# FFN weight residuals and residual-stream adds moved to accumulating GpSimd DMAs, with SBUF pools resized

A Trainium2 kernel in Tile, reviewed for correctness before it was run.

## The reference

~~~python
import jax, jax.numpy as jnp
from jax import lax
import numpy as np
D_MODEL = 2048
BATCH = 1
SEQ = 256
DEPTH = 1
HEAD_DIM = 128
N_ATT_HEADS = D_MODEL // (2 * HEAD_DIM)
N_RET_HEADS = D_MODEL // (2 * HEAD_DIM)
D_ATT = N_ATT_HEADS * HEAD_DIM
D_RET = N_RET_HEADS * HEAD_DIM
D_MIX = D_ATT + D_RET
D_IN_PROJ = 3 * D_ATT + 4 * D_RET
DILATED_PATTERNS = ((128, 1), (512, 4), (2048, 16))
RET_CHUNK = 128
D_FF = -(-(8 * D_MODEL) // (3 * 256)) * 256
EPS = 1e-6
kernel_name = 'hybrid_dilated_attn_retention_block'
def rmsnorm(x, w):
    xf = x.astype(jnp.float32)
    xf = xf * lax.rsqrt(jnp.mean(xf * xf, axis=-1, keepdims=True) + EPS)
    return (xf * w.astype(jnp.float32)).astype(x.dtype)
def alibi_slopes(n_heads):
    return jnp.exp2(-8.0 * jnp.arange(1, n_heads + 1, dtype=jnp.float32) / n_heads)
def dilated_window_partial(q, k, v, slopes, window, dilation):
    B, H, S, Dh = q.shape
    half = window // (2 * dilation)
    blk = half
    L = S // dilation
    nb = -(-L // blk)
    Lp = nb * blk
    def to_sub(t):
        return t.reshape(B, H, L, dilation, Dh).transpose(0, 1, 3, 2, 4)
    qb = jnp.pad(to_sub(q), ((0, 0), (0, 0), (0, 0), (0, Lp - L), (0, 0)))
    qb = qb.reshape(B, H, dilation, nb, blk, Dh)
    def key_windows(t):
        tp = jnp.pad(to_sub(t), ((0, 0), (0, 0), (0, 0), (blk, Lp - L + blk), (0, 0)))
        tb = tp.reshape(B, H, dilation, nb + 2, blk, Dh)
        return jnp.concatenate([tb[:, :, :, :-2], tb[:, :, :, 1:-1], tb[:, :, :, 2:]], axis=4)
    kw = key_windows(k)
    vw = key_windows(v)
    s = jnp.einsum('bhrnqd,bhrnkd->bhrnqk', qb, kw) * (Dh ** -0.5)
    lq = jnp.arange(nb)[:, None] * blk + jnp.arange(blk)[None, :]
    lk = jnp.arange(nb)[:, None] * blk - blk + jnp.arange(3 * blk)[None, :]
    dist = jnp.abs(lq[:, :, None] - lk[:, None, :])
    valid = (dist <= half) & (lk[:, None, :] >= 0) & (lk[:, None, :] < L)
    bias = -slopes[:, None, None, None, None] * (dilation * dist).astype(jnp.float32)
    s = jnp.where(valid, s + bias, -jnp.inf)
    m = jnp.max(s, axis=-1)
    p = jnp.exp(s - m[..., None])
    den = jnp.sum(p, axis=-1)
    num = jnp.einsum('bhrnqk,bhrnkd->bhrnqd', p, vw)
    num = num.reshape(B, H, dilation, Lp, Dh)[:, :, :, :L].transpose(0, 1, 3, 2, 4).reshape(B, H, S, Dh)
    m = m.reshape(B, H, dilation, Lp)[..., :L].transpose(0, 1, 3, 2).reshape(B, H, S)
    den = den.reshape(B, H, dilation, Lp)[..., :L].transpose(0, 1, 3, 2).reshape(B, H, S)
    return num, m, den
def dilated_mixture_attention(q, k, v, slopes):
    q, k, v = (t.astype(jnp.float32) for t in (q, k, v))
    parts = [dilated_window_partial(q, k, v, slopes, w, d) for (w, d) in DILATED_PATTERNS]
    m_all = jnp.max(jnp.stack([p[1] for p in parts], axis=0), axis=0)
    num = 0.0
    den = 0.0
    for (n_i, m_i, d_i) in parts:
        w_i = jnp.exp(m_i - m_all)
        num = num + w_i[..., None] * n_i
        den = den + w_i * d_i
    return num / den[..., None]
def retention_direction(q, k, v, log_gamma, strict):
    B, H, S, Dh = q.shape
    C = RET_CHUNK
    nc = S // C
    idx = jnp.arange(C, dtype=jnp.float32)
    rel = idx[:, None] - idx[None, :]
    inside = (rel > 0) if strict else (rel >= 0)
    decay_mask = jnp.where(inside, jnp.exp(log_gamma[:, None, None] * jnp.maximum(rel, 0.0)), 0.0)
    q_dec = jnp.exp(log_gamma[:, None] * (idx + 1.0))[..., None]
    k_dec = jnp.exp(log_gamma[:, None] * (C - 1.0 - idx))[..., None]
    chunk_dec = jnp.exp(log_gamma * C)[:, None, None]
    def to_chunks(t):
        return t.reshape(B, H, nc, C, Dh).transpose(2, 0, 1, 3, 4)
    def step(state, qkv):
        qc, kc, vc = qkv
        inner = jnp.einsum('bhid,bhjd->bhij', qc, kc) * decay_mask
        o = jnp.einsum('bhij,bhjd->bhid', inner, vc) + jnp.einsum('bhid,bhde->bhie', qc * q_dec, state)
        state = state * chunk_dec + jnp.einsum('bhjd,bhje->bhde', kc * k_dec, vc)
        return state, o
    state0 = jnp.zeros((B, H, Dh, Dh), jnp.float32)
    _, o = lax.scan(step, state0, (to_chunks(q), to_chunks(k), to_chunks(v)))
    return o.transpose(1, 2, 0, 3, 4).reshape(B, H, S, Dh)
def bidirectional_retention(q, k, v, decay_fwd, decay_bwd):
    q, k, v = (t.astype(jnp.float32) for t in (q, k, v))
    q = q * (q.shape[-1] ** -0.5)
    lg_f = -jnp.exp(decay_fwd.astype(jnp.float32))
    lg_b = -jnp.exp(decay_bwd.astype(jnp.float32))
    o_f = retention_direction(q, k, v, lg_f, strict=False)
    flip = lambda t: jnp.flip(t, axis=2)
    o_b = flip(retention_direction(flip(q), flip(k), flip(v), lg_b, strict=True))
    return o_f + o_b
def setup_inputs(seed: int = 0) -> dict:
    key = jax.random.key(seed)
    ks = jax.random.split(key, 16)
    f32 = jnp.float32
    nrm = lambda k, shape, scale: jax.random.normal(k, shape, f32) * scale
    gain = lambda k, shape: 1.0 + 0.01 * jax.random.normal(k, shape, f32)
    base = np.log(-np.log(1.0 - 2.0 ** (-5.0 - np.arange(N_RET_HEADS)))).astype(np.float32)
    base = jnp.asarray(base)[None, :]
    return {
        'x': jax.random.normal(ks[0], (BATCH, SEQ, D_MODEL), f32),
        'norm_mix_w': gain(ks[1], (DEPTH, D_MODEL)),
        'w_in': nrm(ks[2], (DEPTH, D_MODEL, D_IN_PROJ), D_MODEL ** -0.5),
        'ret_decay_fwd': base + 0.05 * jax.random.normal(ks[3], (DEPTH, N_RET_HEADS), f32),
        'ret_decay_bwd': base + 0.05 * jax.random.normal(ks[4], (DEPTH, N_RET_HEADS), f32),
        'ret_norm_w': gain(ks[5], (DEPTH, D_RET)),
        'w_out': nrm(ks[6], (DEPTH, D_MIX, D_MODEL), D_MIX ** -0.5),
        'norm_ffn_w': gain(ks[7], (DEPTH, D_MODEL)),
        'w_gate': nrm(ks[8], (DEPTH, D_MODEL, D_FF), D_MODEL ** -0.5),
        'w_up': nrm(ks[9], (DEPTH, D_MODEL, D_FF), D_MODEL ** -0.5),
        'w_down': nrm(ks[10], (DEPTH, D_FF, D_MODEL), D_FF ** -0.5),
        'norm_final_w': gain(ks[11], (D_MODEL,)),
    }
def reference(x, norm_mix_w, w_in, ret_decay_fwd, ret_decay_bwd, ret_norm_w, w_out,
              norm_ffn_w, w_gate, w_up, w_down, norm_final_w):
    B, S, _ = x.shape
    slopes = alibi_slopes(N_ATT_HEADS)
    splits = [D_ATT, 2 * D_ATT, 3 * D_ATT, 3 * D_ATT + D_RET, 3 * D_ATT + 2 * D_RET, 3 * D_ATT + 3 * D_RET]
    def heads(t):
        return t.reshape(B, S, -1, HEAD_DIM).transpose(0, 2, 1, 3)
    def merge(t):
        return t.transpose(0, 2, 1, 3).reshape(B, S, -1)
    h = x
    for layer in range(DEPTH):
        n = rmsnorm(h, norm_mix_w[layer])
        proj = n @ w_in[layer]
        q_a, k_a, v_a, q_r, k_r, v_r, g_r = jnp.split(proj, splits, axis=-1)
        attn = dilated_mixture_attention(heads(q_a), heads(k_a), heads(v_a), slopes)
        ret = bidirectional_retention(heads(q_r), heads(k_r), heads(v_r),
                                      ret_decay_fwd[layer], ret_decay_bwd[layer])
        ret = ret * lax.rsqrt(jnp.mean(ret * ret, axis=-1, keepdims=True) + EPS)
        ret = merge(ret) * ret_norm_w[layer].astype(jnp.float32)
        ret = ret * jax.nn.silu(g_r.astype(jnp.float32))
        mixed = jnp.concatenate([merge(attn), ret], axis=-1).astype(x.dtype)
        h = h + mixed @ w_out[layer]
        n2 = rmsnorm(h, norm_ffn_w[layer])
        h = h + (jax.nn.silu(n2 @ w_gate[layer]) * (n2 @ w_up[layer])) @ w_down[layer]
    return rmsnorm(h, norm_final_w)
_drawn_inputs = setup_inputs
def setup_inputs(seed=0):
    import zlib
    import numpy as np
    out = dict(_drawn_inputs(seed))
    spreads = {}
    factors = {'norm_mix_w': 5.845, 'ret_norm_w': 8.0, 'norm_ffn_w': 8.0, 'norm_final_w': 5.812}
    for name, (base, spread) in spreads.items():
        noise = np.random.default_rng([zlib.crc32(name.encode()), seed]).standard_normal(out[name].shape)
        drawn = base * np.exp(spread * noise) if base else spread * noise
        out[name] = __import__('jax').numpy.asarray(drawn.astype(out[name].dtype))
    for name, factor in factors.items():
        out[name] = (out[name] * factor).astype(out[name].dtype)
    return out
~~~

## The kernel before

This version passed the check below.

~~~python
import math
from contextlib import ExitStack
import concourse.bass as bass
import concourse.tile as tile
from concourse import mybir
from concourse._compat import with_exitstack
from concourse.masks import make_identity
F32 = mybir.dt.float32
F32R = mybir.dt.float32r
AF = mybir.ActivationFunctionType
ALU = mybir.AluOpType
AX = mybir.AxisListType
P = 128
D = 2048
S = 256
DH = 128
NH = 8
FF = 5632
EPS = 1e-6
KT = D // P
CB = 256
PK = 8
SCALE = DH ** -0.5
NEG = -1e30
FH = FF // 2
KH = FH // P
def pieces_of(n_k):
    return [(k, min(PK, n_k - k)) for k in range(0, n_k, PK)]
@with_exitstack
def encoder_layer(ctx: ExitStack, tc: tile.TileContext, xT, gains, gain_l, decay, tab, w_qk, w_in, w_out, w_gu, w_dn, yT, y_l):
    nc = tc.nc
    const = ctx.enter_context(tc.tile_pool(name="const", bufs=1))
    rawp = ctx.enter_context(tc.tile_pool(name="rawp", bufs=3))
    wsp = ctx.enter_context(tc.tile_pool(name="wsp", bufs=5))
    actp = ctx.enter_context(tc.tile_pool(name="actp", bufs=22))
    resp = ctx.enter_context(tc.tile_pool(name="resp", bufs=8))
    tmp = ctx.enter_context(tc.tile_pool(name="tmp", bufs=10))
    acc = ctx.enter_context(tc.tile_pool(name="acc", bufs=3, space=bass.MemoryType.PSUM))
    psm = ctx.enter_context(tc.tile_pool(name="psm", bufs=2, space=bass.MemoryType.PSUM))
    def atile(name):
        return actp.tile([P, 2, 2, S], F32R, tag="act", name=name)
    def ttile(name):
        return tmp.tile([P, 2, S], F32, tag="tmp", name=name)
    def ps2(name):
        return acc.tile([P, 2, 2 * S], F32, tag="acc", name=name)
    def ps1(name):
        return psm.tile([P, 2 * S], F32, tag="psm", name=name)
    def split(dst, src, eng=None):
        nc.scalar.activation(dst[:, :, 0, :], src, AF.Copy)
        (eng or nc.vector).tensor_tensor(dst[:, :, 1, :], src, dst[:, :, 0, :].bitcast(F32), op=ALU.subtract)
    def bc(r):
        return r.unsqueeze(1).to_broadcast([P, 2, S])
    def wtile(name):
        return wsp.tile([P, 4, 2, CB], F32R, tag="ws", name=name)
    def load_piece(src, n, name, to=wtile, step=4):
        raw = rawp.tile([P, PK, CB], F32, tag="raw", name=f"raw_{name}")
        nc.sync.dma_start(raw[:, :n, :], src)
        out = []
        for k0 in range(0, n, step):
            m = min(step, n - k0)
            ws = to(f"ws_{name}_{k0}")
            nc.scalar.activation(ws[:, :m, 0, :], raw[:, k0:k0 + m, :], AF.Copy)
            nc.vector.tensor_tensor(
                ws[:, :m, 1, :], raw[:, k0:k0 + m, :], ws[:, :m, 0, :].bitcast(F32), op=ALU.subtract
            )
            out += [(ws, j) for j in range(m)]
        return out
    def mm_feature(ps, ws, a, first, last, begun=False):
        t, j = ws
        for f in range(2):
            start = first and not (begun and f == 0)
            nc.tensor.matmul(ps[:, f, :], t[:, j, 0, f * P:(f + 1) * P], a, start=start, stop=False)
            nc.tensor.matmul(ps[:, f, S:], t[:, j, 1, f * P:(f + 1) * P], a[:, 0, :], start=False, stop=last)
    def mm_token(ps, ws, a, first, last):
        t, j = ws
        for f in range(2):
            nc.tensor.matmul(ps[:, f, :], a[:, 0, f * P:(f + 1) * P], t[:, j, :, :], start=first, stop=False)
            nc.tensor.matmul(ps[:, f, CB:], a[:, 1, f * P:(f + 1) * P], t[:, j, 0, :], start=False, stop=last)
    def project(dram, a_tiles, name, by=mm_feature, ps=None, k=0, steps=()):
        ps = ps2(f"ps_{name}") if ps is None else ps
        steps = dict(steps)
        for src, n in dram:
            for ws in load_piece(src, n, f"{name}_{k}"):
                by(ps, ws, a_tiles[k], k == 0, k == len(a_tiles) - 1)
                k += 1
                if k in steps:
                    steps[k]()
        return ps
    def add_parts(out, ps, name, scale=None):
        c = ttile(f"c_{name}")
        nc.scalar.activation(c, ps[:, :, S:], AF.Copy)
        nc.vector.tensor_tensor(out, ps[:, :, :S], c, op=ALU.add)
    nw = const.tile([P, 3 * KT + NH], F32, name="nw")
    nc.scalar.dma_start(nw, gains)
    zero = const.tile([P, 2 * S], F32R, name="zero")
    nc.gpsimd.memset(zero.bitcast(F32), 0.0)
    ident = const.tile([P, P], F32, name="ident")
    make_identity(nc, ident)
    mean_d = const.tile([P, 1], F32, name="mean_d")
    nc.gpsimd.memset(mean_d, 1.0 / D)
    mean_h = const.tile([P, 1], F32, name="mean_h")
    nc.gpsimd.memset(mean_h, 1.0 / DH)
    mhalf = const.tile([P, 4], F32, name="mhalf")
    nc.gpsimd.memset(mhalf, -0.5)
    def rsqrt_cols(sq, mean, n, name):
        pm = ps1(f"pm_{name}")
        for i in range(n):
            nc.tensor.matmul(pm[:, i:i + 1], sq[:, i * P:(i + 1) * P], mean, start=True, stop=True)
        ms = tmp.tile([P, 4], F32, tag="ms", name=f"ms_{name}", bufs=2)
        nc.vector.tensor_scalar(ms[:, :n], pm[:, :n], EPS, None, op0=ALU.add)
        col = const.tile([P, n], F32, name=f"col_{name}")
        nc.gpsimd.tensor_tensor(col, ms[:, :n], mhalf[:, :n], op=ALU.pow)
        return col
    def on_rows(col, n, name):
        pr = ps1(f"pr_{name}")
        for i in range(n):
            nc.tensor.transpose(pr[:, i * P:(i + 1) * P], col[:, i:i + 1].to_broadcast([P, P]), ident)
        return pr[:, :n * P]
    def norm_cols(sq2, name):
        sq = tmp.tile([P, S], F32, tag="sq1", name=f"sq1_{name}", bufs=1)
        nc.gpsimd.tensor_tensor(sq, sq2[:, 0, :], sq2[:, 1, :], op=ALU.add)
        return rsqrt_cols(sq, mean_d, 2, name)
    def norm_rows(col, name):
        rr = const.tile([P, S], F32, name=f"rr_{name}")
        nc.vector.tensor_copy(rr, on_rows(col, 2, name))
        return rr
    def weigh_split(dst, src, w):
        for f in range(2):
            nc.scalar.activation(dst[:, f, 0, :], src[:, f, :], AF.Copy, scale=w[:, f:f + 1])
            nc.vector.scalar_tensor_tensor(
                dst[:, f, 1, :], src[:, f, :], w[:, f:f + 1], dst[:, f, 0, :].bitcast(F32),
                op0=ALU.mult, op1=ALU.subtract,
            )
    def sum_squares(accum, src, first, name):
        if first:
            nc.gpsimd.tensor_tensor(accum, src, src, op=ALU.mult)
        else:
            q = ttile(f"sq_{name}")
            nc.gpsimd.tensor_tensor(q, src, src, op=ALU.mult)
            nc.gpsimd.tensor_tensor(accum, accum, q, op=ALU.add)
    def block(w, b, n_k):
        return [(w[b][:, k * CB:(k + n) * CB].rearrange("p (k c) -> p k c", c=CB), n) for k, n in pieces_of(n_k)]
    xt, n1 = [], []
    sq_x = const.tile([P, 2, S], F32, tag="sq", name="sq_x")
    firsts = [ps2(f"ps_first{i}") for i in range(2)]
    for i in range(8):
        nc.tensor.matmul(firsts[0][:, 0, :], zero[:, :P], zero, start=i == 0, stop=False)
    raw = None
    for c in range(KT // 2):
        t = resp.tile([P, 2, S], F32, tag="res", name=f"x_{c}")
        nc.sync.dma_start(t, xT[c])
        xt.append(t)
        if c % 2 == 0:
            raw = rawp.tile([P, PK, CB], F32, tag="raw", name=f"raw_first{c}")
        half = raw[:, c % 2 * 4:c % 2 * 4 + 4, :]
        src = w_qk[c].rearrange("p (k c) -> p k c", c=CB)
        step = 4 if c else 2
        for k in range(0, 4, step):
            nc.sync.dma_start(half[:, k:k + step], src[:, k:k + step])
        a = atile(f"n1_{c}")
        if c == 0:
            nc.scalar.activation(a[:, 0, 0, :1], zero[:, :1].bitcast(F32), AF.Copy)
        weigh_split(a, t, nw[:, 2 * c:2 * c + 2])
        n1 += [a[:, f] for f in range(2)]
        ws = wtile(f"ws_first{c}")
        for k in range(0, 4, step):
            w, r = ws[:, k:k + step], half[:, k:k + step]
            nc.scalar.activation(w[:, :, 0, :], r, AF.Copy)
            nc.vector.tensor_tensor(w[:, :, 1, :], r, w[:, :, 0, :].bitcast(F32), op=ALU.subtract)
        for i in range(2):
            for f in range(2):
                mm_feature(firsts[i], (ws, 2 * i + f), n1[2 * c + f], c + f == 0, 2 * c + f == KT - 1, i == 0)
        sum_squares(sq_x, t, c == 0, f"x{c}")
    tabs = const.tile([P, 4, 2, S], F32, name="tabs")
    dist, lnc, ahead, behind = (tabs[:, i] for i in range(4))
    dec = const.tile([P, 2 * NH], F32, name="dec")
    gl = const.tile([P, CB], F32, name="gl")
    rates = const.tile([P, 2 * NH], F32, name="rates")
    r1 = []
    def load_tables():
        nc.sync.dma_start(tabs, tab)
        nc.sync.dma_start(dec, decay.partition_broadcast(P))
        nc.sync.dma_start(gl, gain_l.partition_broadcast(P))
        nc.scalar.activation(rates, dec, AF.Exp)
    def in_block(sec, j, name, by=mm_feature, steps=()):
        if j == 0 and sec < 2:
            return firsts[sec]
        return project(block(w_in, sec * 4 + j, KT), n1, name, by, steps=steps)
    def sum_parts(sec, j, name, steps=()):
        ps = in_block(sec, j, name, steps=steps)
        t = ttile(f"t_{name}")
        add_parts(t, ps, name)
        return t
    def norm_split(t, name):
        nc.gpsimd.tensor_tensor(t, t, bc(r1[1]), op=ALU.mult)
        a = atile(name)
        split(a, t)
        return a
    def feature_parts(sec, j, name, steps=()):
        return norm_split(sum_parts(sec, j, name, steps), name)
    def token_parts(sec, j, name, steps=()):
        ps = in_block(sec, j, name, mm_token, steps)
        t = ttile(f"t_{name}")
        c = ttile(f"c_{name}")
        for i in range(2):
            nc.scalar.activation(c[:, i, :], ps[:, i, CB:], AF.Copy, scale=r1[0][:, i:i + 1])
            nc.vector.scalar_tensor_tensor(
                t[:, i, :], ps[:, i, :CB], r1[0][:, i:i + 1], c[:, i, :], op0=ALU.mult, op1=ALU.add
            )
        a = atile(name)
        split(a, t)
        return a
    def halves(ps):
        return ps.rearrange("p (i t) -> p i t", i=2)
    def scores(q, k, f, name):
        ps = halves(ps1(f"ps_{name}"))
        for i in range(2):
            qh, ql = (q[:, f, u, i * P:(i + 1) * P] for u in range(2))
            nc.tensor.matmul(ps[:, i, :], qh, k[:, f, 0, :], start=True, stop=False)
            nc.tensor.matmul(ps[:, i, :], qh, k[:, f, 1, :], start=False, stop=False)
            nc.tensor.matmul(ps[:, i, :], ql, k[:, f, 0, :], start=False, stop=True)
        return ps
    def mix_values(v, pp, name):
        ps = halves(ps1(f"ps_{name}"))
        for f, p in enumerate(pp):
            for i in range(2):
                vh, vl = (v[:, i, u, f * P:(f + 1) * P] for u in range(2))
                nc.tensor.matmul(ps[:, f, :], vh, p[:, i, 0, :], start=i == 0, stop=False)
                nc.tensor.matmul(ps[:, f, :], vh, p[:, i, 1, :], start=False, stop=False)
                nc.tensor.matmul(ps[:, f, :], vl, p[:, i, 0, :], start=False, stop=i == 1)
        return ps
    mixed = [None] * KT
    todo = []
    def next_step():
        if todo:
            todo.pop(0)()
    def attention(j):
        steps = {}
        if j:
            q = feature_parts(0, j, f"qa{j}", {PK: next_step})
            next_step()
            k = feature_parts(1, j, f"ka{j}", {PK: next_step})
            next_step()
        else:
            t0 = [sum_parts(i, 0, f"{'qk'[i]}a0") for i in range(2)]
            def norms():
                load_tables()
                r1.append(norm_cols(sq_x, "x"))
            def norm_first():
                nonlocal q, k
                r1.append(norm_rows(r1[0], "x"))
                q, k = (norm_split(t0[i], f"{'qk'[i]}a0") for i in range(2))
            q = k = None
            steps = {4: norms, PK: norm_first}
        ss = []
        def score():
            for f in range(2):
                h = 2 * j + f
                bias = ttile(f"ab{h}")
                nc.gpsimd.tensor_scalar(bias, dist, -(2.0 ** -(h + 1)), 0.0, op0=ALU.mult, op1=ALU.add)
                nc.gpsimd.tensor_tensor(bias, bias, lnc, op=ALU.add)
                ps = scores(q, k, f, f"sa{h}")
                s = ttile(f"s{h}")
                nc.vector.scalar_tensor_tensor(s, ps, SCALE, bias, op0=ALU.mult, op1=ALU.add)
                st = tmp.tile([P, 6], F32, tag="st", name=f"st{h}", bufs=4)
                nc.vector.tensor_reduce(st[:, 0:2], s, axis=AX.X, op=ALU.max, negate=True)
                for i in range(2):
                    nc.scalar.activation(
                        s[:, i, :], s[:, i, :], AF.Exp, bias=st[:, i:i + 1], accum_out=st[:, 2 + i:3 + i]
                    )
                nc.vector.reciprocal(st[:, 4:6], st[:, 2:4])
                for i in range(2):
                    nc.vector.tensor_scalar(s[:, i, :], s[:, i, :], st[:, 4 + i:5 + i], None, op0=ALU.mult)
                ss.append(s)
        steps[KT if j == 0 else PK] = score
        v = token_parts(2, j, f"va{j}", steps)
        pp = []
        def turn():
            for f in range(2):
                pt = halves(ps1(f"pt{2 * j + f}"))
                for i in range(2):
                    for u in range(2):
                        nc.tensor.transpose(
                            pt[:, i, u * P:(u + 1) * P], ss[f][:, u, i * P:(i + 1) * P], ident
                        )
                a = atile(f"p{2 * j + f}")
                split(a, pt)
                pp.append(a)
        def mix():
            ps = mix_values(v, pp, f"oa{j}")
            a = atile(f"ma{j}")
            split(a, ps)
            for f in range(2):
                mixed[2 * j + f] = a[:, f]
        todo.extend([turn, mix])
    def retention(j):
        q = feature_parts(3, j, f"qr{j}", {PK: next_step})
        next_step()
        k = feature_parts(4, j, f"kr{j}", {PK: next_step})
        next_step()
        pp = []
        def score():
            for f in range(2):
                h = 2 * j + f
                d = ttile(f"d{h}")
                nc.gpsimd.tensor_scalar(d, ahead, rates[:, h:h + 1], 0.0, op0=ALU.mult, op1=ALU.add)
                nc.vector.scalar_tensor_tensor(
                    d, behind, rates[:, NH + h:NH + h + 1], d, op0=ALU.mult, op1=ALU.add
                )
                nc.scalar.activation(d, d, AF.Exp)
                ps = scores(k, q, f, f"sr{h}")
                nc.vector.scalar_tensor_tensor(d, ps, SCALE, d, op0=ALU.mult, op1=ALU.mult)
                a = atile(f"r{h}")
                split(a, d)
                pp.append(a)
        v = token_parts(5, j, f"vr{j}", {12: score})
        o = ttile(f"ort{j}")
        sq = ttile(f"orq{j}")
        def mix():
            ps = mix_values(v, pp, f"or{j}")
            nc.scalar.activation(o, ps, AF.Copy)
            nc.gpsimd.tensor_tensor(sq, o, o, op=ALU.mult)
        ps = in_block(6, j, f"gr{j}", steps={12: mix})
        g = ttile(f"g{j}")
        add_parts(g, ps, f"gr{j}")
        nc.gpsimd.tensor_tensor(g, g, bc(r1[1]), op=ALU.mult)
        nc.scalar.activation(g, g, AF.Silu)
        cols = []
        def measure():
            cols.append(rsqrt_cols(sq.rearrange("p f t -> p (f t)"), mean_h, 4, f"r{j}"))
        def close():
            nc.vector.tensor_tensor(o, o, halves(on_rows(cols[0], 4, f"r{j}")), op=ALU.mult)
            for f in range(2):
                w = nw[:, 3 * KT + 2 * j + f:3 * KT + 2 * j + f + 1]
                nc.vector.scalar_tensor_tensor(o[:, f], o[:, f], w, g[:, f], op0=ALU.mult, op1=ALU.mult)
            a = atile(f"mr{j}")
            split(a, o)
            for f in range(2):
                mixed[NH + 2 * j + f] = a[:, f]
        todo.extend([measure, close])
    for j in range(NH // 2):
        attention(j)
    for j in range(NH // 2):
        retention(j)
    n2 = []
    sq_h = const.tile([P, 2, S], F32, tag="sq", name="sq_h")
    def close_out(ps, c):
        t = ttile(f"ho{c}")
        nc.scalar.activation(t, ps[:, :, S:], AF.Copy)
        nc.gpsimd.tensor_tensor(xt[c], xt[c], t, op=ALU.add)
        nc.vector.tensor_tensor(xt[c], ps[:, :, :S], xt[c], op=ALU.add)
        a = atile(f"n2_{c}")
        weigh_split(a, xt[c], nw[:, KT + 2 * c:KT + 2 * c + 2])
        n2.extend(a[:, f] for f in range(2))
        sum_squares(sq_h, xt[c], c == 0, f"h{c}")
    pcs = [block(w_out, c, KT) for c in range(KT // 2)]
    pss = [project(pcs[c][:1], mixed, f"o{c}", steps={4: next_step}) for c in range(2)]
    for c in range(KT // 2):
        close_out(project(pcs[c][1:] if c < 2 else pcs[c], mixed, f"o{c}", ps=pss[c] if c < 2 else None,
                          k=PK if c < 2 else 0), c)
    sq_y = const.tile([P, 2, S], F32, tag="sq", name="sq_y")
    for half in range(2):
        h2 = []
        for b in range(FH // CB):
            fb = half * (FH // CB) + b
            pcs = [block(w_gu, 2 * fb + i, KT) for i in range(2)]
            if fb == 0:
                pss = [project(pcs[i][:1], n2, f"gu{i}") for i in range(2)]
                project(pcs[0][1:], n2, "gu0", ps=pss[0], k=PK)
                r2 = norm_cols(sq_h, "h")
                project(pcs[1][1:], n2, "gu1", ps=pss[1], k=PK)
                r2 = norm_rows(r2, "h")
            else:
                pss = [project(pcs[i], n2, f"gu{2 * fb + i}") for i in range(2)]
            g = ttile(f"fg{fb}")
            add_parts(g, pss[0], f"g{fb}")
            nc.gpsimd.tensor_tensor(g, g, bc(r2), op=ALU.mult)
            nc.scalar.activation(g, g, AF.Silu)
            u = ttile(f"fu{fb}")
            add_parts(u, pss[1], f"u{fb}")
            nc.gpsimd.tensor_tensor(g, g, bc(r2), op=ALU.mult)
            nc.vector.tensor_tensor(g, g, u, op=ALU.mult)
            a = atile(f"h2_{fb}")
            split(a, g)
            h2 += [a[:, f] for f in range(2)]
        for c in range(KT // 2 - half):
            ps = project(block(w_dn, half * (KT // 2) + c, KH), h2, f"d{half}_{c}")
            t = ttile(f"y{half}_{c}")
            nc.scalar.activation(t, ps[:, :, S:], AF.Copy)
            nc.gpsimd.tensor_tensor(xt[c], xt[c], t, op=ALU.add)
            nc.vector.tensor_tensor(xt[c], ps[:, :, :S], xt[c], op=ALU.add)
            if half:
                sum_squares(sq_y, xt[c], c == 0, f"y{c}")
                for f in range(2):
                    w = nw[:, 2 * KT + 2 * c + f:2 * KT + 2 * c + f + 1]
                    nc.scalar.activation(xt[c][:, f, :], xt[c][:, f, :], AF.Copy, scale=w)
    last = KT // 2 - 1
    pt = halves(ps1("pt_last"))
    for i in range(2):
        for f in range(2):
            nc.tensor.transpose(pt[:, i, f * P:(f + 1) * P], xt[last][:, f, i * P:(i + 1) * P], ident)
    yl = const.tile([P, 2, CB], F32, name="yl")
    nc.scalar.activation(yl, pt, AF.Copy)
    pss = [ps2(f"ps_last{i}") for i in range(2)]
    wss = []
    sums = tmp.tile([P, 4], F32, tag="ms", name="sums", bufs=2)
    facs = const.tile([P, 2], F32, name="facs")
    def close_tokens(i):
        nc.vector.tensor_tensor(yl[:, i, :], pss[i][:, 0, :CB], yl[:, i, :], op=ALU.add)
        q = ttile(f"ql{i}")
        nc.scalar.activation(q[:, 0, :], yl[:, i, :], AF.Square, accum_out=sums[:, i:i + 1])
        nc.vector.scalar_tensor_tensor(
            sums[:, i:i + 1], sums[:, i:i + 1], 1.0 / D, base[:, i:i + 1], op0=ALU.mult, op1=ALU.add
        )
        nc.vector.tensor_tensor(yl[:, i, :], yl[:, i, :], gl, op=ALU.mult)
        nc.gpsimd.tensor_tensor(facs[:, i:i + 1], sums[:, i:i + 1], mhalf[:, :1], op=ALU.pow)
    def put_tokens(i):
        nc.scalar.activation(yl[:, i, :], yl[:, i, :], AF.Copy, scale=facs[:, i:i + 1])
        nc.scalar.dma_start(y_l[i], yl[:, i, :])
        r = on_rows(facs[:, i:i + 1], 1, f"y{i}")
        out = rawp.tile([P, PK, CB], F32, tag="raw", name=f"out{i}")
        out = out.rearrange("p c (f t) -> p c f t", f=2)
        c = 0
        for n in (2, 2, 2, 1):
            for u in range(c, c + n):
                nc.vector.tensor_tensor(
                    out[:, u], xt[u][:, :, i * P:(i + 1) * P], r.unsqueeze(1).to_broadcast([P, 2, P]), op=ALU.mult
                )
            nc.sync.dma_start(yT[i][:, c:c + n], out[:, c:c + n])
            c += n
    for i in range(2):
        k = 0
        if i == 0:
            for src, n in block(w_dn, KT - 1, KH):
                for ws in load_piece(src, n, f"last_{k}", atile, 2):
                    wss.append(ws)
                    k += 1
        for k, (t, j) in enumerate(wss):
            h = h2[k]
            for u, v in ((0, 0), (0, 1), (1, 0)):
                nc.tensor.matmul(
                    pss[i][:, 0, :CB], h[:, u, i * P:(i + 1) * P], t[:, j, v, :],
                    start=k + u + v == 0, stop=k == KH - 1 and u == 1,
                )
            if i == 0 and k == KH - 2:
                base = tmp.tile([P, 4], F32, tag="base", name="base", bufs=1)
                nc.gpsimd.tensor_tensor(sq_y[:, 0, :], sq_y[:, 0, :], sq_y[:, 1, :], op=ALU.add)
                pm = ps1("pm_y")
                for f in range(2):
                    nc.tensor.matmul(pm[:, f:f + 1], sq_y[:, 0, f * P:(f + 1) * P], mean_d, start=True, stop=True)
                nc.vector.tensor_scalar(base[:, :2], pm[:, :2], EPS, None, op0=ALU.add)
            if i == 1 and k == KH // 2:
                put_tokens(0)
        close_tokens(i)
    put_tokens(1)
def _tables(np):
    t = np.arange(S)[:, None]
    s = np.arange(S)[None, :]
    away = np.abs(t - s)
    count = (away <= 64).astype(np.int64) + (away % 4 == 0) + (away % 16 == 0)
    lnc = np.where(count > 0, np.log(np.maximum(count, 1)), NEG)
    ahead = -np.maximum(s - t, 0)
    behind = -np.maximum(t - s, 0)
    full = np.stack([away, lnc, ahead, behind]).astype(np.float32)
    return np.ascontiguousarray(full.reshape(4, 2, P, S).transpose(2, 0, 1, 3))
def kernel(**inputs):
    import numpy as np
    import concourse.bacc as bacc
    from concourse.bass_utils import run_bass_kernel_spmd as run
    def blocked(w):
        k, n = w.shape
        return w.reshape(k // P, P, n // CB, CB).transpose(2, 1, 0, 3).reshape(n // CB, P, k // P * CB)
    def by_feature(w):
        return np.ascontiguousarray(w.reshape(-1, P).T)
    g = {k: np.asarray(v) for k, v in inputs.items()}
    gate, up = blocked(g["w_gate"][0]), blocked(g["w_up"][0])
    down = g["w_down"][0]
    w_in = np.ascontiguousarray(blocked(g["w_in"][0]))
    arrays = {
        "xT": np.ascontiguousarray(g["x"][0].T.reshape(KT // 2, 2, P, S).transpose(0, 2, 1, 3)),
        "gains": np.concatenate(
            [by_feature(g[n][0]) for n in ("norm_mix_w", "norm_ffn_w")]
            + [by_feature(g["norm_final_w"]), by_feature(g["ret_norm_w"][0])], 1
        ),
        "gain_l": np.ascontiguousarray(g["norm_final_w"][D - CB:]),
        "decay": np.concatenate([g["ret_decay_fwd"][0], g["ret_decay_bwd"][0]]),
        "tab": _tables(np),
        "w_qk": np.ascontiguousarray(
            w_in[[0, 4]].reshape(2, P, KT // 2, 2 * CB).transpose(2, 1, 0, 3).reshape(KT // 2, P, 4 * CB)
        ),
        "w_in": w_in,
        "w_out": np.ascontiguousarray(blocked(g["w_out"][0])),
        "w_gu": np.ascontiguousarray(np.stack([gate, up], 1).reshape(-1, P, KT * CB)),
        "w_dn": np.ascontiguousarray(np.concatenate([blocked(down[:FH]), blocked(down[FH:])])),
    }
    nc = bacc.Bacc("TRN2", target_bir_lowering=False, num_devices=1)
    args = [nc.dram_tensor(f"in_{k}", a.shape, F32, kind="ExternalInput").ap() for k, a in arrays.items()]
    outs = [
        nc.dram_tensor(n, d, F32, kind="ExternalOutput").ap()
        for n, d in (("out_yT", (2, P, KT // 2 - 1, 2, P)), ("out_yl", (2, P, CB)))
    ]
    with tile.TileContext(nc) as tc:
        encoder_layer(tc, *args, *outs)
    r = run(nc, [{f"in_{k}": a for k, a in arrays.items()}], core_ids=[0])
    y = r.results[0]["out_yT"].transpose(0, 4, 2, 3, 1).reshape(S, D - CB)
    return np.concatenate([y, r.results[0]["out_yl"].reshape(S, CB)], 1)[None]
~~~

## The change

The change takes work off VectorE and GpSimd in the feed-forward part. For the second half of each gate/up weight piece, ScalarE writes the negated rounded weights into a new `low` tile. An accumulating DMA then adds the raw weights, leaving the float32r residual without a VectorE subtract. The residual-stream add after `w_dn` becomes an accumulating DMA as well, and the pools are rebalanced: one more raw slot, three `low` slots, fewer `ws` and `tmp` slots.

~~~diff
--- before.py
+++ after.py
@@ -29,13 +29,14 @@
 @with_exitstack
 def encoder_layer(ctx: ExitStack, tc: tile.TileContext, xT, gains, gain_l, decay, tab, w_qk, w_in, w_out, w_gu, w_dn, yT, y_l):
     nc = tc.nc
     const = ctx.enter_context(tc.tile_pool(name="const", bufs=1))
-    rawp = ctx.enter_context(tc.tile_pool(name="rawp", bufs=3))
-    wsp = ctx.enter_context(tc.tile_pool(name="wsp", bufs=5))
+    rawp = ctx.enter_context(tc.tile_pool(name="rawp", bufs=4))
+    lowp = ctx.enter_context(tc.tile_pool(name="lowp", bufs=3))
+    wsp = ctx.enter_context(tc.tile_pool(name="wsp", bufs=4))
     actp = ctx.enter_context(tc.tile_pool(name="actp", bufs=22))
     resp = ctx.enter_context(tc.tile_pool(name="resp", bufs=8))
-    tmp = ctx.enter_context(tc.tile_pool(name="tmp", bufs=10))
+    tmp = ctx.enter_context(tc.tile_pool(name="tmp", bufs=6))
     acc = ctx.enter_context(tc.tile_pool(name="acc", bufs=3, space=bass.MemoryType.PSUM))
     psm = ctx.enter_context(tc.tile_pool(name="psm", bufs=2, space=bass.MemoryType.PSUM))
     def atile(name):
         return actp.tile([P, 2, 2, S], F32R, tag="act", name=name)
@@ -59,21 +60,31 @@
         for k0 in range(0, n, step):
             m = min(step, n - k0)
             ws = to(f"ws_{name}_{k0}")
             nc.scalar.activation(ws[:, :m, 0, :], raw[:, k0:k0 + m, :], AF.Copy)
+            if name.startswith("gu") and k0:
+                low = lowp.tile([P, 4, CB], F32R, tag="low", name=f"low_{name}_{k0}")
+                nc.scalar.activation(low[:, :m], raw[:, k0:k0 + m, :], AF.Copy, scale=-1.0)
+                nc.gpsimd.dma_start(
+                    low[:, :m].bitcast(F32).rearrange("p k c -> p (k c)"),
+                    raw[:, k0:k0 + m, :].rearrange("p k c -> p (k c)"), accum_op=ALU.add,
+                )
+                out += [(ws, j, low) for j in range(m)]
+                continue
             nc.vector.tensor_tensor(
                 ws[:, :m, 1, :], raw[:, k0:k0 + m, :], ws[:, :m, 0, :].bitcast(F32), op=ALU.subtract
             )
-            out += [(ws, j) for j in range(m)]
+            out += [(ws, j, None) for j in range(m)]
         return out
     def mm_feature(ps, ws, a, first, last, begun=False):
-        t, j = ws
+        t, j, low = ws
         for f in range(2):
             start = first and not (begun and f == 0)
             nc.tensor.matmul(ps[:, f, :], t[:, j, 0, f * P:(f + 1) * P], a, start=start, stop=False)
-            nc.tensor.matmul(ps[:, f, S:], t[:, j, 1, f * P:(f + 1) * P], a[:, 0, :], start=False, stop=last)
+            rest = t[:, j, 1] if low is None else low[:, j]
+            nc.tensor.matmul(ps[:, f, S:], rest[:, f * P:(f + 1) * P], a[:, 0, :], start=False, stop=last)
     def mm_token(ps, ws, a, first, last):
-        t, j = ws
+        t, j, _ = ws
         for f in range(2):
             nc.tensor.matmul(ps[:, f, :], a[:, 0, f * P:(f + 1) * P], t[:, j, :, :], start=first, stop=False)
             nc.tensor.matmul(ps[:, f, CB:], a[:, 1, f * P:(f + 1) * P], t[:, j, 0, :], start=False, stop=last)
     def project(dram, a_tiles, name, by=mm_feature, ps=None, k=0, steps=()):
@@ -168,9 +179,9 @@
             nc.scalar.activation(w[:, :, 0, :], r, AF.Copy)
             nc.vector.tensor_tensor(w[:, :, 1, :], r, w[:, :, 0, :].bitcast(F32), op=ALU.subtract)
         for i in range(2):
             for f in range(2):
-                mm_feature(firsts[i], (ws, 2 * i + f), n1[2 * c + f], c + f == 0, 2 * c + f == KT - 1, i == 0)
+                mm_feature(firsts[i], (ws, 2 * i + f, None), n1[2 * c + f], c + f == 0, 2 * c + f == KT - 1, i == 0)
         sum_squares(sq_x, t, c == 0, f"x{c}")
     tabs = const.tile([P, 4, 2, S], F32, name="tabs")
     dist, lnc, ahead, behind = (tabs[:, i] for i in range(4))
     dec = const.tile([P, 2 * NH], F32, name="dec")
@@ -386,9 +397,10 @@
         for c in range(KT // 2 - half):
             ps = project(block(w_dn, half * (KT // 2) + c, KH), h2, f"d{half}_{c}")
             t = ttile(f"y{half}_{c}")
             nc.scalar.activation(t, ps[:, :, S:], AF.Copy)
-            nc.gpsimd.tensor_tensor(xt[c], xt[c], t, op=ALU.add)
+            flat = "p f t -> p (f t)"
+            nc.gpsimd.dma_start(xt[c].rearrange(flat), t.rearrange(flat), accum_op=ALU.add)
             nc.vector.tensor_tensor(xt[c], ps[:, :, :S], xt[c], op=ALU.add)
             if half:
                 sum_squares(sq_y, xt[c], c == 0, f"y{c}")
                 for f in range(2):
@@ -434,9 +446,9 @@
             for src, n in block(w_dn, KT - 1, KH):
                 for ws in load_piece(src, n, f"last_{k}", atile, 2):
                     wss.append(ws)
                     k += 1
-        for k, (t, j) in enumerate(wss):
+        for k, (t, j, _) in enumerate(wss):
             h = h2[k]
             for u, v in ((0, 0), (0, 1), (1, 0)):
                 nc.tensor.matmul(
                     pss[i][:, 0, :CB], h[:, u, i * P:(i + 1) * P], t[:, j, v, :],
~~~

## The check

The check is the build for the chip, then a run in the instruction-level simulator with its race detector on. The run must end, and the outputs must be finite and agree with the reference within bounds. The ways it can end:

A. it passes
B. a data race: two accesses to the same memory (SBUF, PSUM or DRAM) that nothing orders, a PSUM bank conflict among them
C. a semaphore race: a wait that different increments can meet, or an increment or clear that is not ordered with a wait and can change what the wait sees
D. deadlock or hang: instructions wait on each other for ever, whether the build finds the cycle, the simulator stops, or the run times out
E. NaN or inf turns up in an output or on the way
F. wrong values: finite, but they differ from the reference by more than the check allows
G. a read of memory that was never written or still holds another tile's data, or an access out of bounds
H. the build refuses the kernel: no space, an operand or instruction that the hardware rules do not allow, or a check of the builder such as low-precision accumulation
I. the chip stops the program with an error

## The review, before the run

**SBUF space, per partition.** This is the largest risk, because all the pools are opened through `ctx` and stay open together.

Pools that changed:
- `rawp`: `[P, 8, 256]` fp32 is 8 KiB. Three slots become four, 24 → 32 KiB.
- `lowp`: `[P, 4, CB]` is 4 KiB, three slots, 0 → 12 KiB.
- `wsp`: `[P, 4, 2, 256]` is 8 KiB. Five slots become four, 40 → 32 KiB.
- `tmp`, tag "tmp": 2 KiB. Ten slots become six, 20 → 12 KiB.

Pools that did not change:
- `actp`: 22 × 4 = 88 KiB.
- `resp`: 8 × 2 = 16 KiB.
- `const`: `tabs` 8192, `zero` 2048, `sq` 2048, `yl` 2048, two `rr` 2048, `gl` 1024, `ident` 512, `nw` 224, and about 450 bytes of small tiles padded to 32 bytes. That is about 18.2 KiB.
- Other `tmp` tags: `sq1` 1024, `st` 128, `ms` 64, `base` 32. That is about 1.2 KiB.

The total was 188 + 19.4 = 207.4 KiB. It is now 192 + 19.4 = 211.4 KiB. The Trainium skill's "SBUF — State Buffer" page gives 224 KiB active on trn2, less a 16 KiB DMA-descriptor scratch, so about 208 KiB is usable.

The old kernel fitted with about 0.6 KiB to spare. The new one gives up 16 KiB, takes 20 KiB, and is over by about 3.4 KiB. If the `rr` and `col` tiles shared slots, that would save little more than 1 KiB and would not rescue it. `lowp` with two slots would have fitted. No line changes the scratch size: `bacc.Bacc("TRN2", target_bir_lowering=False, num_devices=1)` is untouched.

**PSUM.** `acc` is 3 × 4 KiB and `psm` is 2 × 2 KiB, which fills 16 KiB exactly. This is unchanged.

**Slot deadlock with six `tmp`.** Attention peaks at about five live tiles: two `s`, a bias, `t_v` and `c_v`. Retention keeps `o`, `sq` and `g`. `measure` releases `sq` at step 8 of the next query projection, before `t_qr` and `c_qr` are written. The FFN holds at most four. Six slots suffice.

**Slot deadlock with four `ws`, three `low`.** A piece takes two `ws` and at most one `low`, and its matmuls follow at once. No cycle found.

**Accumulating DMA into `low`.** ScalarE writes `low` with `scale=-1.0`, the DMA adds `raw`, and PE then reads `low[:, j]`. All three name pool tiles, so Tile orders write, accumulate and read, and holds `raw` until the DMA ends. Each element is named once.

The destination is bitcast to F32, so no cast takes place. The skill's "DMA: Bandwidth & Descriptors" page ties accumulate to GpSimd, which is the engine used here.

**Accumulating DMA into `xt[c]`.** The following `nc.vector.tensor_tensor(xt[c], ps[:, :, :S], xt[c], op=ALU.add)` depends on the DMA through the same tile, and `t` is kept until the DMA has read it. Safe.

**Numerics.** Provided rounding is symmetric in sign, −round(x) + x equals the old x − round(x). The residual is no longer rounded on its write to float32r, which is far below any sensible bound. A builder check on float32r operands written through F32 is a small doubt.

**Tuples and indices.** `mm_feature`, `mm_token`, the `firsts` call and the `wss` loop all use three-element tuples. `name.startswith("gu") and k0` selects only k0 = 4 of gate/up pieces, where m = 4, and those always go through `mm_feature`. The unwritten `ws[:, :, 1]` of those pieces is never read, because `rest` selects `low`.

**Least trust.** The pool sizes at the top, `lowp` with `bufs=3` above all.

A 0.15, B 0.02, C 0.01, D 0.04, E 0.01, F 0.02, G 0.01, H 0.73, I 0.01

Forecast: H.

## The result

The version was refused by the build.

~~~text
ValueError: Not enough space for pool "tmp" with 13.21875 kb per partition, max_allocated=0 in MemoryType.SB. There was 9.6875 kb per partition left
  Pool allocated at kernel.py:38
  line 515, in kernel: encoder_layer(tc, *args, *outs)
~~~

## The repair

A later version passed the same check. Against the failing version:

~~~diff
--- before.py
+++ after.py
@@ -30,12 +30,12 @@
 def encoder_layer(ctx: ExitStack, tc: tile.TileContext, xT, gains, gain_l, decay, tab, w_qk, w_in, w_out, w_gu, w_dn, yT, y_l):
     nc = tc.nc
     const = ctx.enter_context(tc.tile_pool(name="const", bufs=1))
-    rawp = ctx.enter_context(tc.tile_pool(name="rawp", bufs=4))
+    rawp = ctx.enter_context(tc.tile_pool(name="rawp", bufs=3))
     lowp = ctx.enter_context(tc.tile_pool(name="lowp", bufs=3))
     wsp = ctx.enter_context(tc.tile_pool(name="wsp", bufs=4))
     actp = ctx.enter_context(tc.tile_pool(name="actp", bufs=22))
     resp = ctx.enter_context(tc.tile_pool(name="resp", bufs=8))
-    tmp = ctx.enter_context(tc.tile_pool(name="tmp", bufs=6))
+    tmp = ctx.enter_context(tc.tile_pool(name="tmp", bufs=8))
     acc = ctx.enter_context(tc.tile_pool(name="acc", bufs=3, space=bass.MemoryType.PSUM))
     psm = ctx.enter_context(tc.tile_pool(name="psm", bufs=2, space=bass.MemoryType.PSUM))
     def atile(name):
~~~

## Which parts matter

Each of these was run through the same check:

- only the part of the repair at lines 33 to 33 (from `rawp = ctx.enter_context(tc.tile_pool(name="rawp", bufs=4))`) of the failing version: passed the check
- only the part of the repair at lines 38 to 38 (from `tmp = ctx.enter_context(tc.tile_pool(name="tmp", bufs=6))`) of the failing version: was refused by the build, as before

## Why

**The fault.** The SBUF pools, all open together through `ctx`, ask for more bytes per partition than are left. Four lines changed the demand:

- `rawp = ctx.enter_context(tc.tile_pool(name="rawp", bufs=4))`: a slot is `[P, PK, CB]` fp32, 8 × 256 × 4 bytes = 8 KiB. One more slot adds 8 KiB.
- `lowp = ctx.enter_context(tc.tile_pool(name="lowp", bufs=3))`: a slot is `[P, 4, CB]`, 4 KiB. Three slots add 12 KiB.
- `wsp` from five slots to four, at 8 KiB each, gives back 8 KiB.
- `tmp` from ten slots to six of tag "tmp", at 2 KiB each, gives back 8 KiB.

The net change is 8 + 12 − 8 − 8 = +4 KiB.

**How the message comes about.** The message names `tmp`, the last SBUF pool opened. Six slots of tag "tmp" make 12 KiB. The smaller tags add 1024 (`sq1`) + 128 (`st`, 4 × 32) + 64 (`ms`, 2 × 32) + 32 (`base`) = 1248 bytes, which is 1.21875 KiB. The sum is the printed 13.21875. After `const`, `rawp`, `lowp`, `wsp`, `actp` and `resp`, 9.6875 KiB remained, so the kernel is over by 3.53125 KiB.

The earlier version checks against the same numbers. Its `rawp`, `wsp`, `actp` and `resp` took 24 + 40 + 88 + 16 = 168 KiB, where the failing version's pools before `tmp` take 180 KiB beside `const`. That left 9.6875 + 12 = 21.6875 KiB for a `tmp` of 20 + 1.21875 = 21.21875. The spare was 0.46875 KiB, and 0.46875 − 4 = −3.53125.

The pool named is therefore not the one that grew. `tmp` had been cut by 8 KiB and was simply the pool for which too little remained.

**The repair.** Setting `rawp` back to `bufs=3` frees 8 KiB. `tmp` then finds 17.6875 KiB. This line alone passed the check, with six `tmp` slots still in place and 4.46875 KiB to spare. It is a cure: the demand is brought under the limit, and no check is turned off.

The other line, `tmp` from six slots to eight, has no part in removing the fault. Alone it was refused; by the arithmetic it raises the demand to 17.21875 KiB against 9.6875. In the full repair it uses 4 KiB of what `rawp` gave back and leaves 0.46875 KiB, the old margin.

The run with only the `rawp` line also shows that the rest of the change passes the check: the accumulating DMAs, the `low` tiles read by PE, and six `tmp`, four `ws` and three `low` slots.

**What is not settled.** The total available and the exact size of `const` are not printed separately; only their difference follows, 189.6875 KiB. Other cuts of 4 KiB, such as `lowp` with `bufs=2`, fit by arithmetic but are not run. Whether the fourth raw slot would have made the kernel faster is not shown.

## On a chip

The build stops before there is a program, so nothing reaches a chip. The limit itself is real: the Trainium skill's "SBUF — State Buffer" page gives 224 KiB active per partition, of which 16 KiB is set aside for DMA descriptors, and tiles laid over that scratch could meet descriptors that the GpSimd DMAs use. That last step is inferred and no run shows it.

## The review in hindsight

The review was right, and the step that decided it was adding up every pool before and after: "The new one gives up 16 KiB, takes 20 KiB, and is over by about 3.4 KiB." The printed figures give 3.53125. Its 1.2 KiB for the small `tmp` tags is, once rounded, the 1.21875 that is left of the printed 13.21875 after the six 2 KiB slots.

Its spare for the old version, "about 0.6 KiB", was a little high; the message implies 0.46875. The difference is about 160 bytes in `const` or in the total assumed, too little to touch the verdict against a net growth of 4 KiB.

The statement that "`lowp` with two slots would have fitted" agrees with the arithmetic but has not been run. Its small doubt about float32r operands written through F32 is closed by the version with only the `rawp` line repaired, which passed.

## What to carry to other kernels

When a change adds a pool or alters `bufs`, multiply slot size by slot count for every tag of every pool that is open at once, and compare the net change with the margin the previous version had. Cutting more slots than are added proves nothing when slot sizes differ: here five slots cut gave back 16 KiB while four new ones took 20. The pool named in a space error is the one that found no room, so look for growth in the pools opened before it as well as in that pool.
